# Residual stack: gated linear attention, feed-forwards, differential attention, convolution, softmax attention

A Trainium2 kernel in raw Bass, and a series of changes to it. Each change is traced through the code, then its result is given.

The weights arrive as a stream of units: the sync engine loads them into `raw`, the scalar engine writes a high part to `whi`, the vector engine writes the remainder to `wlo`, and the tensor engine multiplies from this ring of eight. In the last mixer, `MB_PLAN` lists for each unit which attention steps run beside the products, and the engines follow it in their own queues. For one head, `mb_scores` fills a PSUM bank, `mb_exp` writes unnormalised probabilities to `mp`, `mb_pT` transposes them into bank 6, `mb_copy` moves them to `mpT`, and `mb_av` multiplies them with `mv` into bank 7. Semaphores such as `mb_exp`, `mb_pT_filled`, `mb_pT` and `mb_av` count finished heads (`mb_exp` twice per head) and order the engines, and the slots of `mp` and `mpT` are reused in rotation.

## The inputs

The reference program's inputs, by name, type and shape:

~~~text
x: float32 [1, 256, 1024]
p: float32 [2, 1, 256, 256]
norm_mix: float32 [2, 1024]
norm_ffn: float32 [2, 1024]
ffn_w_in: float32 [2, 1024, 5632]
ffn_w_out: float32 [2, 2816, 1024]
ple_norm: float32 [2, 1024]
ple_w_gate: float32 [2, 1024, 1024]
ple_w_proj: float32 [2, 256, 1024]
gla_w_in: float32 [1, 1024, 3104]
gla_w_gate_f: float32 [1, 16, 512]
gla_b_gate_f: float32 [1, 512]
gla_w_gate_b: float32 [1, 16, 512]
gla_b_gate_b: float32 [1, 512]
gla_g_out: float32 [1, 256]
gla_w_out: float32 [1, 1024, 1024]
diff_w_in: float32 [1, 1024, 3072]
diff_g_q: float32 [1, 2, 64]
diff_g_k: float32 [1, 2, 64]
diff_lam_q1: float32 [1, 64]
diff_lam_k1: float32 [1, 64]
diff_lam_q2: float32 [1, 64]
diff_lam_k2: float32 [1, 64]
diff_g_sub: float32 [1, 128]
diff_w_out: float32 [1, 1024, 1024]
ssd_w_in: float32 [0, 1024, 6208]
ssd_conv_w: float32 [0, 5, 4096]
ssd_conv_b: float32 [0, 4096]
ssd_dt_bias_f: float32 [0, 32]
ssd_a_log_f: float32 [0, 32]
ssd_dt_bias_b: float32 [0, 32]
ssd_a_log_b: float32 [0, 32]
ssd_d: float32 [0, 32]
ssd_g_norm: float32 [0, 2048]
ssd_w_out: float32 [0, 2048, 1024]
dil_w_in: float32 [0, 1024, 9216]
dil_g_q: float32 [0, 3, 64]
dil_g_k: float32 [0, 3, 64]
dil_w_out: float32 [0, 1024, 1024]
norm_g_2: float32 [2, 1024]
conv_w_in_2: float32 [1, 1024, 4096]
conv_w_2: float32 [1, 3, 1024]
conv_w_out_2: float32 [1, 1024, 1024]
attn_w_in_2: float32 [1, 1024, 4096]
q_norm_g_2: float32 [1, 64]
k_norm_g_2: float32 [1, 64]
attn_w_out_2: float32 [1, 1024, 1024]
~~~

## The kernel

This version passes the check below. Parts that the changes do not touch are left out, as marked.

~~~python
import math
from contextlib import ExitStack
import numpy as np
import concourse.bass as bass
from concourse import mybir
from concourse.alu_op_type import AluOpType as ALU
F32 = mybir.dt.float32
F32R = mybir.dt.float32r
U32 = mybir.dt.uint32
ACT = mybir.ActivationFunctionType
AXX = mybir.AxisListType.X
P = 128
SEQ, D = 256, 1024
TT = SEQ // P
KT = D // P
NW = 512
EPS = 1e-6
FF = (-((-8 * D) // 3) + 255) // 256 * 256
FKT = FF // P
FT = FF // 256
PLE = 256
HALF = D // 2
GLA_H, GLA_HK, GLA_HV, GLA_C, GLA_R = 4, 128, 256, 64, 16
GLA_K = GLA_H * GLA_HK
DF_H, DF_HD = 8, 64
LAMBDA_INIT = 0.8 - 0.6 * math.exp(-0.3)
MB_H, MB_HD = 16, 64
CONV_K = 3
IN, OUT = KT // 2, [KT // 4] * 4
LAYER = [IN] * FT + [FKT // 2] * 2 + [IN, 1] * 2
TILES = [1] + [IN] * 6 + [IN] * 2 + LAYER
GLA_IN, GLA_OUT, FFN_IN0 = 0, 7, 9
FFN_OUT0 = FFN_IN0 + FT
PLE0 = FFN_OUT0 + 2
DF_IN = PLE0 + 4
TILES += [IN] * 6 + [IN] * 2 + LAYER
DF_OUT = DF_IN + 6
FFN_IN1 = DF_OUT + 2
FFN_OUT1 = FFN_IN1 + FT
PLE1 = FFN_OUT1 + 2
CV_IN = PLE1 + 4
TILES += [IN] * 8 + [IN] * 2
CV_OUT = CV_IN + 8
MB_IN = CV_OUT + 2
TILES += [IN] * 8 + OUT
MB_OUT = MB_IN + 8
END = [0]
for _n in TILES:
    END.append(END[-1] + _n)
UNITS = END[-1]
RAW, RING = 4, 8
AHEAD = 6
def plan(first, tiles, steps):
    base = END[first]
    found = [(base + u, 1, n, step, arg) for u, row in steps.items() for n, (step, arg) in enumerate(row)]
    found += [(END[first + t + 1], 2, 0, "tile", t) for t in range(tiles)]
    return [(u, step, arg) for u, _, _, step, arg in sorted(found, key=lambda x: x[:3])]
_steps = {1: [("second", 0)]}
for _h in range(MB_H):
    _u = 12 + _h if _h < 8 else 16 + _h
    _pT = _u + (3 if _h < 12 else 2)
    for _step, _at in (("scores", _u), ("exp", _u + 1), ("pT", _pT), ("av", _pT + (2 if _h < 14 else 1))):
        _steps.setdefault(_at, []).append((_step, _h))
for _n, _u in enumerate(((4, 6, 7), (8, 10, 11), (17, 19, 20), (20, 22, 23))):
    for _step, _at in zip(("sums", "unit", "qkT"), _u):
        _steps.setdefault(_at, []).append((_step, _n))
for _u, _step in ((29, ("z", 0)), (31, ("half", 0)), (34, ("z", 1)), (35, ("half", 1))):
    _steps.setdefault(_u, []).append(_step)
MB_PLAN = plan(MB_IN, 8, _steps)
MB_QK = (0, 1, 3, 4)
C_NORM, C_GLA, C_DF, C_QG, C_KG, C_CONV, N_COLS = 0, 64, 66, 67, 68, 69, 69 + KT * CONV_K
K_ID, K_TRI, K_MASK, K_COS, K_SIN, K_DIST, N_CONST = 0, 128, 384, 640, 768, 896, 896 + 384
R_GQ, R_GK, R_LAM, N_ROWS = 0, 128, 256, 512
T_BANKS = (4, 5, 6, 7)
class Count:
    def __init__(self, sem):
        self.sem, self.value, self.turn, self.rate = sem, {}, None, {}
    def up(self, name, by=1):
        self.value[name] = self.value.get(name, 0) + by
        return self.value[name]
    def wait(self, eng, name, value):
        if self.turn is not None:
            eng.wait_ge(self.sem(name), self.turn * self.rate[name] + value)
        elif value > 0:
            eng.wait_ge(self.sem(name), value)
    def enter(self, turn, rate):
        self.turn, self.rate, self.before = turn, rate, dict(self.value)
    def leave(self, turns):
        for name, value in self.value.items():
            step = value - self.before.get(name, 0)
            assert step in (0, self.rate.get(name, 0)), (name, step)
            self.value[name] = value + step * (turns - 1)
        self.turn = None
def build(nc, stream, x, p, cols_d, rows_d, consts_d, wgate_d, out):
    ctx = ExitStack()
    with ctx:
        def sb(name, shape, dt=F32, scope=ctx):
            return scope.enter_context(nc.sbuf_tensor(name, shape, dt))
        sems = {}
        def sem(name):
            if name not in sems:
                sems[name] = ctx.enter_context(nc.semaphore(name))
            return sems[name]
        bank = [ctx.enter_context(nc.psum_tensor(f"bank{b}", [P, NW], F32)) for b in range(8)]
# ... lines 105 to 108 left out
        X = (sb("x_hi", [P, KT, SEQ], F32R), sb("x_lo", [P, KT, SEQ], F32R))
        Y = (sb("y_hi", [P, KT, SEQ], F32R), sb("y_lo", [P, KT, SEQ], F32R))
        PT = (sb("p_hi", [P, 2, SEQ], F32R), sb("p_lo", [P, 2, SEQ], F32R))
# ... lines 112 to 120 left out
        rstd_q = sb("rstd_q", [P, TT])
        ident = consts[:, K_ID:K_ID + P]
        def phase():
            return ExitStack()
        s = phase()
        qk_tok = sb("gla_qk_tok", [P, 2, TT, GLA_K], scope=s)
        la = sb("gla_log_a", [P, TT, 2 * GLA_K], scope=s)
        qkT = sb("gla_qkT", [P, 2, GLA_H * SEQ], scope=s)
        qE = sb("gla_qE", [P, 2, GLA_H * SEQ], scope=s)
        kE = sb("gla_kE", [P, 2, GLA_H * SEQ], scope=s)
# ... lines 131 to 140 left out
        kDt = la[:, :, :].rearrange("p t n -> p (t n)").rearrange("p (d t n) -> p d t n", d=2, t=TT)
        probs = qkT[:, 0, :].rearrange("p (t n) -> p t n", t=TT)
        st_even = kE[:, :, :].rearrange("p a n -> p (a n)").rearrange("p (s n) -> p s n", n=GLA_HV)
        st_odd = gtmp[:, :, :].rearrange("p a n -> p (a n)").rearrange("p (s n) -> p s n", n=GLA_HV)
# ... lines 145 to 147 left out
        M = (sb("mid_hi", [P, FKT, SEQ], F32R, scope=s), sb("mid_lo", [P, FKT, SEQ], F32R, scope=s))
# ... lines 149 to 162 left out
        rot = sb("df_rot", [P, 2, 2, TT, P], scope=s)
        dss = sb("df_ss", [P, 3, TT * 8], scope=s)
        dstat = sb("df_stat", [P, 2, 16], scope=s)
        lam = sb("df_lam", [P, 8], scope=s)
        s.close()
        dp = dtok[:, :, :, :].rearrange("p a t n -> p (a t n)").rearrange("p (b c q k) -> p b c q k", b=2, c=2, q=TT)
        da = dsq[:, :, :].rearrange("p b (q k) -> p b q k", q=TT)
        daT = dm2
        s = phase()
        cact = sb("cv_act", [P, 2, TT, 2, P], scope=s)
        cprod = sb("cv_prod", [P, 2, TT, 2, P], scope=s)
        cu = sb("cv_u", [P, 2, SEQ + CONV_K - 1], scope=s)
        cc = sb("cv_c", [P, 4, SEQ], scope=s)
        s.close()
        s = phase()
        mtok = sb("mb_tok", [P, 2, TT, NW], scope=s)
        msq = sb("mb_sq", [P, TT, NW], scope=s)
        mT = sb("mb_qkT", [P, 2, KT, SEQ], scope=s)
        mv = sb("mb_v", [P, TT, D], scope=s)
        mz = sb("mb_z", [P, TT, D], scope=s)
        mgain = sb("mb_gain", [P, 2], scope=s)
        mss = sb("mb_ss", [P, 3, TT * 8], scope=s)
        mstat = sb("mb_stat", [P, 2, 4], scope=s)
        msum = sb("mb_sum", [P, TT, MB_H], scope=s)
        mrec = sb("mb_rec", [P, TT, MB_H], scope=s)
        mo = sb("mb_o", [P, TT, D], scope=s)
        ms2 = sb("mb_s", [P, 2, 3 * P], scope=s)
        mp = sb("mb_p", [P, 4, 3 * P], scope=s)
        mpT = sb("mb_pT", [P, 3, 3 * P], scope=s)
        s.close()
        block = ctx.enter_context(nc.Block())
        def layer(n):
            return (FFN_IN0, FFN_OUT0, PLE0) if n == 0 else (FFN_IN1, FFN_OUT1, PLE1)
        @block.sync
        def _(sp):
            sp.dma_start(h[:, :, :], x.rearrange("(t p) d -> p t d", p=P)).then_inc(sem("x_in"), 16)
            sp.dma_start(consts[:, :], consts_d).then_inc(sem("consts_in"), 16)
            sp.dma_start(cols[:, :], cols_d).then_inc(sem("cols_in"), 16)
            for u in range(RAW):
                sp.dma_start(raw[:, u, :], stream[u]).then_inc(sem(f"raw{u}"), 16)
            sp.dma_start(wg[:, :], wgate_d).then_inc(sem("wg_in"), 16)
            sp.dma_start(p_tok[:, :, :, :], p.rearrange("l (t p) d -> p l t d", p=P)).then_inc(sem("p_in"), 16)
            sp.dma_start(rows[:, :], rows_d.to_broadcast([P, N_ROWS])).then_inc(sem("rows_in"), 16)
            with sp.Fori(1, UNITS // RAW) as i:
                for u in range(RAW):
                    sp.wait_ge(sem("w_lo"), i * RAW + (u - RAW + 1))
                    sp.dma_start(raw[:, u, :], stream[i * RAW + u]).then_inc(sem(f"raw{u}"), 16)
            for n in range(UNITS // RAW * RAW, UNITS):
                sp.wait_ge(sem("w_lo"), n - RAW + 1)
                sp.dma_start(raw[:, n % RAW, :], stream[n]).then_inc(sem(f"raw{n % RAW}"), 16)
            for half in range(2):
                sp.wait_ge(sem("h_new"), 28 + 2 * (half + 1))
                sp.dma_start(out.rearrange("(t p) d -> p t d", p=P)[:, :, half * HALF:(half + 1) * HALF],
                             h[:, :, half * HALF:(half + 1) * HALF]).then_inc(sem("out_done"), 16)
            sp.wait_ge(sem("out_done"), 32)
        @block.gpsimd
        def _(pool):
            c = Count(sem)
            def power(src, mean, dst, n, scale, gain=None):
                nc.gpsimd.tensor_scalar(mean, src, scale, EPS, ALU.mult, ALU.add).then_inc(sem("pool_step"), 1)
                c.wait(pool, "pool_step", c.up("pool_step"))
                last = nc.gpsimd.tensor_tensor(dst, mean, neg_half[:, 0:n], ALU.pow)
                if gain is not None:
                    last.then_inc(sem("pool_step"), 1)
                    c.wait(pool, "pool_step", c.up("pool_step"))
                    last = nc.gpsimd.tensor_scalar(dst, dst, gain, None, ALU.mult)
                return last
            def row_norm(j):
                pool.wait_ge(sem("stats"), 4 * (j + 1))
                nc.gpsimd.tensor_tensor(ms[:, j, 0, :], stats[:, j, 0, :], stats[:, j, 1, :], ALU.add)\
                    .then_inc(sem("pool_step"), 1)
                c.wait(pool, "pool_step", c.up("pool_step"))
                power(ms[:, j, 0, :], ms[:, j, 1, :], rstd[:, j, :], TT, 1.0 / D).then_inc(sem("rstd"), 1)
# ... lines 236 to 254 left out
            for t in range(4):
                pool.wait_ge(sem("mb_ss"), TT * (t + 1))
                power(mss[:, 0, :], mss[:, 1, :], mss[:, 2, :], TT * 8, 1.0 / MB_HD).then_inc(sem("mb_rstd"), 1)
        @block.scalar
        def _(act):
            c = Count(sem)
            pos = [0]
            A = nc.scalar.activation
            def split_to(end):
                for u in range(pos[0], min(end, UNITS)):
                    c.wait(act, f"raw{u % RAW}", 16 * (u // RAW + 1))
                    if u >= RING:
                        c.wait(act, "w_used", u - RING + 1)
                    w = 256 if u == 0 else 2 * NW
                    A(whi[:, u % RING, 0:w], raw[:, u % RAW, 0:w], ACT.Copy).then_inc(sem("w_hi"), 1)
                pos[0] = max(pos[0], min(end, UNITS))
            def lhs_hi(dst, gain, banks):
                for b in banks:
                    c.wait(act, "lhs_filled", c.up("lhs_filled"))
                    kt = 2 * (b - T_BANKS[0])
                    for k in range(2):
                        scale = 1.0 if gain is None else gain(kt + k)
                        last = A(dst[0][:, kt + k, :], bank[b][:, k * SEQ:(k + 1) * SEQ], ACT.Copy, scale=scale)
                    last.then_inc(sem("lhs_hi"), 1)
            def norm_gain(j):
                return lambda kt: cols[:, C_NORM + j * KT + kt:C_NORM + j * KT + kt + 1]
            def squares(j, half):
                if j:
                    act.wait_ge(sem("h_new"), 4 * (j - 1) + 2 * (half + 1))
                for t in range(TT):
                    c.wait(act, "stats", c.value.get("stats", 0))
                    A(junk[:, :], h[:, t, half * HALF:(half + 1) * HALF], ACT.Square,
                      accum_out=stats[:, j, half, t:t + 1]).then_inc(sem("stats"), 1)
                    c.up("stats")
            def next_lhs(j, dst, tile):
                first = tile + 1
                split_to(END[first] + 2 + AHEAD)
                lhs_hi(dst, norm_gain(j), (4, 5))
                squares(j, 0)
                split_to(END[first + 1] + 1 + AHEAD)
                lhs_hi(dst, norm_gain(j), (6, 7))
                squares(j, 1)
            def evacuate(tile, j, dst, width, signal, func=ACT.Copy, scale=None):
                split_to(END[tile + 1] + AHEAD)
                act.wait_ge(sem("rstd"), j + 1)
                c.wait(act, "w_used", END[tile + 1])
                for t in range(TT):
                    A(dst(t), bank[2 * (tile % 2) + t][:, 0:width], func,
                      scale=(scale if scale is not None else rstd[:, j, :])[:, t:t + 1]).then_inc(sem(signal), 1)
            act.wait_ge(sem("cols_in"), 16)
            act.wait_ge(sem("x_in"), 16)
# ... lines 306 to 315 left out
            for g in range(4):
                act.wait_ge(sem("gla_abs"), g + 1)
                A(gtmp[:, g, :], gtmp[:, g, :], ACT.Exp, scale=-1.0).then_inc(sem("gla_expabs"), 1)
            for g in range(4):
                act.wait_ge(sem("gla_expabs"), g + 1)
                A(gtmp[:, g, :], gtmp[:, g, :], ACT.Ln, bias=1.0).then_inc(sem("gla_ln"), 1)
            evacuate(GLA_IN + 3, 0, lambda t: gv[:, t, 0:NW], NW, "gla_in")
            for g in range(4):
                act.wait_ge(sem("gla_qkT_filled"), g + 1)
                A(qkT[:, g // 2, (g % 2) * NW:(g % 2 + 1) * NW], bank[T_BANKS[g]][:, :], ACT.Copy)\
                    .then_inc(sem("gla_qkT"), 1)
            evacuate(GLA_IN + 4, 0, lambda t: gv[:, t, NW:2 * NW], NW, "gla_in")
            for g in range(4):
                act.wait_ge(sem("gla_cum"), g + 1)
                if g == 2:
                    act.wait_ge(sem("gla_gated"), 4)
                for e, sign in enumerate((1.0, -1.0)):
                    A(grown[:, e, (g % 2) * NW:(g % 2 + 1) * NW], bank[T_BANKS[g]][:, :], ACT.Exp, scale=sign)\
                        .then_inc(sem("gla_exp"), 1)
            evacuate(GLA_IN + 5, 0, lambda t: gr[:, t, 0:NW], NW, "gla_in", func=ACT.Silu)
            for g in range(4):
                act.wait_ge(sem("gla_kDt_filled"), g + 1)
                A(kDt[:, g // 2, g % 2, :], bank[T_BANKS[g]][:, :], ACT.Copy).then_inc(sem("gla_kDt"), 1)
            evacuate(GLA_IN + 6, 0, lambda t: gr[:, t, NW:2 * NW], NW, "gla_in", func=ACT.Silu)
            for g in range(4):
# ... lines 341 to 348 left out
            def ffn(n, src):
# ... lines 350 to 352 left out
                def tile(t):
                    split_to(END[t + 1] + AHEAD)
                    c.wait(act, "w_used", END[t + 1])
                    for k in range(TT):
                        A(sg[:, (t - tin) % 2, k, :], bank[2 * (t % 2) + k][:, 0:256], ACT.Silu,
                          scale=rstd[:, j, k:k + 1]).then_inc(sem("ffn_silu"), 1)
                        c.up("ffn_silu")
# ... lines 360 to 372 left out
                act.wait_ge(sem("pT_filled"), n + 1)
                A(PT[0][:, :, :], bank[6][:, :].rearrange("p (k s) -> p k s", k=2), ACT.Copy)\
                    .then_inc(sem("pT_hi"), 1)
                j += 1
# ... lines 377 to 383 left out
                for half in range(2):
# ... lines 385 to 392 left out
                    if half == 0:
                        split_to(END[t + 2] + 2 + AHEAD)
                        lhs_hi(Y if src is X else X, norm_gain(j + 1), (4, 5))
                        squares(j + 1, 0)
                split_to(END[tple + 4] + 1 + AHEAD)
                lhs_hi(Y if src is X else X, norm_gain(j + 1), (6, 7))
                squares(j + 1, 1)
            ffn(0, X)
            for t in range(6):
                dst = (lambda k, t=t: dtok[:, t % 2, k, :]) if t < 4 else \
                    (lambda k, t=t: dv[:, k, (t - 4) * NW:(t - 3) * NW])
                split_to(END[DF_IN + t] + 1 + AHEAD)
                if 2 <= t < 4:
                    act.wait_ge(sem("df_T_filled"), 2 * (t - 1))
                if t >= 2:
                    for b in range(2):
# ... lines 409 to 411 left out
                        A(dT[:, (t - 2) // 2, hd:hd + 2, :],
                          bank[T_BANKS[g % 4]][:, :].rearrange("p (a s) -> p a s", a=2), ACT.Copy)\
                            .then_inc(sem("df_T"), 1)
                evacuate(DF_IN + t, 3, dst, NW, "df_in")
# ... lines 416 to 421 left out
            def df_exp(hd):
                act.wait_ge(sem("df_max"), 3 * (hd + 1))
                if hd >= 2:
                    act.wait_ge(sem("df_a"), 2 * (hd - 1))
                for m in range(2):
                    for q in range(TT):
                        A(dp[:, hd % 2, m, q, :], bank[T_BANKS[2 * (hd % 2) + m]][:, q * SEQ:(q + 1) * SEQ], ACT.Exp,
                          scale=DF_HD ** -0.5, bias=dstat[:, hd % 2, 4 + 2 * m + q:5 + 2 * m + q],
                          accum_out=dstat[:, hd % 2, 8 + 2 * m + q:9 + 2 * m + q]).then_inc(sem("df_exp"), 1)
            def df_copy(hd):
                act.wait_ge(sem("df_aT_filled"), hd + 1)
                if hd >= 2:
                    act.wait_ge(sem("df_av"), hd - 1)
                A(daT[:, hd % 2, :], bank[hd % 2][:, :], ACT.Copy).then_inc(sem("df_aT"), 1)
            act.wait_ge(sem("df_lam"), 2)
            A(lam[:, 2:4], lam[:, 0:2], ACT.Exp).then_inc(sem("df_lamexp"), 1)
            df_exp(0)
            for hd in range(DF_H):
# ... lines 440 to 442 left out
                if hd % 4 == 3:
                    act.wait_ge(sem("df_av"), hd + 1)
                    g = hd // 4
                    for q in range(TT):
                        A(do[:, q, g * NW:(g + 1) * NW], bank[2 + q][:, :], ACT.Copy).then_inc(sem("df_o"), 1)
            for g in range(2):
                act.wait_ge(sem("df_a"), 2 * DF_H)
# ... lines 450 to 456 left out
            def conv_tile(t):
                split_to(END[t + 1] + AHEAD)
                c.wait(act, "w_used", END[t + 1])
                for k in range(TT):
                    A(cact[:, (t - CV_IN) % 2, k, 0, :], bank[2 * (t % 2) + k][:, 2 * P:3 * P], ACT.Copy,
                      scale=rstd[:, 6, k:k + 1])
                    A(cact[:, (t - CV_IN) % 2, k, 1, :], bank[2 * (t % 2) + k][:, 3 * P:4 * P], ACT.Silu,
                      scale=rstd[:, 6, k:k + 1]).then_inc(sem("cv_act"), 1)
                    c.up("cv_act")
# ... lines 466 to 473 left out
            pos[0] += 8
            conv_tile(CV_IN + 7)
            next_lhs(7, X, CV_OUT)
            def mb_tile(t):
                m = MB_QK.index(t) if t in MB_QK else None
                if m is not None:
                    if m >= 2:
                        act.wait_ge(sem("mb_T_filled"), 2 * (m - 1))
                    evacuate(MB_IN + t, 7, lambda k: mtok[:, m % 2, k, :], NW, "mb_in")
                    if m:
                        act.wait_ge(sem("mb_ss"), TT * m)
                    act.wait_ge(sem("mb_in"), TT * (t + 1))
                    for k in range(TT):
                        A(msq[:, k, :], mtok[:, m % 2, k, :], ACT.Square).then_inc(sem("mb_sq"), 1)
                elif t < 6:
                    evacuate(MB_IN + t, 7, lambda k: mv[:, k, t // 3 * NW:(t // 3 + 1) * NW], NW, "mb_in")
                else:
                    evacuate(MB_IN + t, 7, lambda k: mz[:, k, (t - 6) * NW:(t - 5) * NW], NW, "mb_in",
                             func=ACT.Silu)
            def mb_qkT(m):
                for b in range(2):
                    act.wait_ge(sem("mb_T_filled"), 2 * m + b + 1)
                    blk = 4 * (m // 2) + 2 * b
                    A(mT[:, m % 2, blk:blk + 2, :], bank[4 + b][:, :].rearrange("p (a s) -> p a s", a=2),
                      ACT.Copy, scale=mgain[:, m % 2:m % 2 + 1]).then_inc(sem("mb_T"), 1)
            def mb_exp(hd):
                act.wait_ge(sem("mb_max"), hd + 1)
                if hd >= 4:
                    act.wait_ge(sem("mb_pT_filled"), hd - 3)
                for q in range(TT):
                    lo, hi = (0, P) if q == 0 else (P, 3 * P)
                    A(mp[:, hd % 4, lo:hi], ms2[:, hd % 2, lo:hi], ACT.Exp, bias=mstat[:, hd % 2, 2 + q:3 + q],
                      accum_out=msum[:, q, hd:hd + 1]).then_inc(sem("mb_exp"), 1)
            def mb_copy(hd):
                act.wait_ge(sem("mb_pT_filled"), hd + 1)
                if hd >= 3:
                    act.wait_ge(sem("mb_av"), hd - 2)
                A(mpT[:, hd % 3, :], bank[6][:, 0:3 * P], ACT.Copy).then_inc(sem("mb_pT"), 1)
            act.wait_ge(sem("mb_gain"), 1)
            for u, step, arg in MB_PLAN:
                split_to(u + AHEAD + 1)
                if step == "tile":
                    mb_tile(arg)
                elif step == "qkT":
                    mb_qkT(arg)
                elif step == "exp":
                    mb_exp(arg)
                elif step == "pT":
                    mb_copy(arg)
                elif step == "half":
                    lhs_hi(Y, None, (4, 5) if arg == 0 else (6, 7))
            split_to(UNITS)
        @block.vector
        def _(dve):
            c = Count(sem)
            pos = [0]
            V = nc.vector
            def split_to(end):
                for u in range(pos[0], min(end, UNITS)):
                    c.wait(dve, "w_hi", u + 1)
                    w = 256 if u == 0 else 2 * NW
                    V.tensor_tensor(wlo[:, u % RING, 0:w], raw[:, u % RAW, 0:w],
                                    whi[:, u % RING, 0:w].bitcast(F32), ALU.subtract).then_inc(sem("w_lo"), 1)
                pos[0] = max(pos[0], min(end, UNITS))
            def lhs_lo(dst, gain, banks):
                for b in banks:
                    c.wait(dve, "lhs_hi", c.up("lhs_hi"))
                    kt = 2 * (b - T_BANKS[0])
                    if gain is None:
                        V.tensor_tensor(dst[1][:, kt:kt + 2, :], bank[b][:, :].rearrange("p (k s) -> p k s", k=2),
                                        dst[0][:, kt:kt + 2, :].bitcast(F32), ALU.subtract)\
                            .then_inc(sem("lhs"), 1)
                        continue
# ... lines 547 to 551 left out
            def norm_gain(j):
                return lambda kt: cols[:, C_NORM + j * KT + kt:C_NORM + j * KT + kt + 1]
            def residual(tile, half):
                split_to(END[tile + 1] + AHEAD - 2)
                c.wait(dve, "w_used", END[tile + 1])
                for t in range(TT):
                    V.tensor_tensor(h[:, t, half * HALF:(half + 1) * HALF], h[:, t, half * HALF:(half + 1) * HALF],
                                    bank[2 * (tile % 2) + t][:, :], ALU.add).then_inc(sem("h_new"), 1)
            def mixer_out(tile, j, dst):
                residual(tile, 0)
                split_to(END[tile + 1] + 2 + AHEAD)
                lhs_lo(dst, norm_gain(j), (4, 5))
                residual(tile + 1, 1)
                split_to(END[tile + 2] + 1 + AHEAD)
                lhs_lo(dst, norm_gain(j), (6, 7))
# ... lines 567 to 579 left out
            for d in range(2):
                dve.wait_ge(sem("gla_exp"), 4 * (d + 1))
                V.tensor_tensor(qE[:, d, :], qkT[:, 0, :], grown[:, 0, :], ALU.mult).then_inc(sem("gla_gated"), 1)
                V.tensor_tensor(kE[:, d, :], qkT[:, 1, :], grown[:, 1, :], ALU.mult).then_inc(sem("gla_gated"), 1)
                edge = GLA_C - 1 if d == 0 else 0
                V.tensor_copy(decay[:, d, :], grown[:, 0, :].rearrange("p (a i) -> p a i", i=GLA_C)[:, :, edge])\
                    .then_inc(sem("gla_gated"), 1)
# ... lines 587 to 606 left out
                def dec(d, ch, hd=hd):
                    return decay[:, d, hd * 4 + ch:hd * 4 + ch + 1]
# ... lines 609 to 638 left out
            def ffn(n, src):
                tin, tout, tple = layer(n)
                j = 3 * n + 1
                def product(t):
                    split_to(END[t + 1] + AHEAD)
                    for k in range(TT):
                        c.wait(dve, "ffn_silu", c.up("ffn_silu"))
                        V.scalar_tensor_tensor(mid[:, (t - tin) % 2, k, :], bank[2 * (t % 2) + k][:, 256:512],
                                               rstd[:, j, k:k + 1], sg[:, (t - tin) % 2, k, :],
                                               ALU.mult, ALU.mult).then_inc(sem("ffn_mid"), 1)
                def parts(t, kt, at):
                    b = T_BANKS[(t - tin) % 2]
                    src_ap = bank[b][:, :].rearrange("p (k s) -> p k s", k=2)
                    split_to(at + AHEAD)
                    c.wait(dve, "ffn_T_filled", c.up("ffn_T_filled"))
                    V.tensor_scalar(M[0][:, bass.ds(kt, 2), :], src_ap, 1.0, None, ALU.mult)\
                        .then_inc(sem("ffn_hi"), 1)
                    c.wait(dve, "ffn_hi", c.up("ffn_hi"))
                    V.tensor_tensor(M[1][:, bass.ds(kt, 2), :], src_ap, M[0][:, bass.ds(kt, 2), :].bitcast(F32),
                                    ALU.subtract).then_inc(sem("ffn_lhs"), 1)
# ... lines 659 to 677 left out
                V.tensor_tensor(PT[1][:, :, :], bank[6][:, :].rearrange("p (k s) -> p k s", k=2),
                                PT[0][:, :, :].bitcast(F32), ALU.subtract).then_inc(sem("pT"), 1)
                j += 1
                mixer_out(tout, j, src)
# ... lines 682 to 716 left out
            def head_sums(t, sq, ss, sig_sq, sig_ss):
                dve.wait_ge(sem(sig_sq), TT * (t + 1))
                for k in range(TT):
                    V.tensor_reduce(ss[:, 0, k * 8:(k + 1) * 8], sq[:, k, :].rearrange("p (a e) -> p a e", a=8),
                                    AXX, ALU.add).then_inc(sem(sig_ss), 1)
            def head_unit(t, tok, ss, sig_rstd, signal):
                dve.wait_ge(sem(sig_rstd), t + 1)
                for k in range(TT):
                    x3 = tok[:, t % 2, k, :].rearrange("p (a e) -> p a e", a=8)
                    V.tensor_tensor(x3, x3, ss[:, 2, k * 8:(k + 1) * 8].unsqueeze(2).to_broadcast([P, 8, NW // 8]),
                                    ALU.mult).then_inc(sem(signal), 1)
# ... lines 728 to 805 left out
            def conv_product(t):
                split_to(END[t + 1] + AHEAD)
                for k in range(TT):
                    c.wait(dve, "cv_act", c.up("cv_act"))
                    for m in range(2):
                        src = bank[2 * (t % 2) + k][:, (1 - m) * P:(2 - m) * P]
                        last = V.scalar_tensor_tensor(cprod[:, (t - CV_IN) % 2, k, m, :], src, rstd[:, 6, k:k + 1],
                                                      cact[:, (t - CV_IN) % 2, k, m, :], ALU.mult, ALU.mult)
                    last.then_inc(sem("cv_prod"), 1)
            def conv_parts(t, blk, at):
                par = (t - CV_IN) % 2
                b = T_BANKS[par]
                split_to(at + AHEAD)
                c.wait(dve, "cv_T_filled", c.up("cv_T_filled"))
                def tap(k):
                    return cols[:, bass.ds(blk * CONV_K + (C_CONV + k), 1)]
                def step(ins):
                    ins.then_inc(sem("cv_step"), 1)
                    c.wait(dve, "cv_step", c.up("cv_step"))
# ... lines 825 to 868 left out
            def mb_o(hd):
                g = hd // 4
                dve.wait_ge(sem("mb_exp"), TT * (hd + 1))
                V.reciprocal(mrec[:, :, 4 * g:4 * g + 4], msum[:, :, 4 * g:4 * g + 4]).then_inc(sem("mb_recip"), 1)
                dve.wait_ge(sem("mb_recip"), g + 1)
                dve.wait_ge(sem("mb_av"), hd + 1)
                V.tensor_tensor(mo[:, :, g * SEQ:(g + 1) * SEQ].rearrange("p q (a e) -> p q a e", a=4),
                                bank[7][:, :].rearrange("p (q a e) -> p q a e", q=TT, a=4),
                                mrec[:, :, 4 * g:4 * g + 4].unsqueeze(3).to_broadcast([P, TT, 4, MB_HD]), ALU.mult)\
                    .then_inc(sem("mb_o"), 1)
            def mb_y(g):
                dve.wait_ge(sem("mb_o"), 2 * (g + 1))
                dve.wait_ge(sem("mb_in"), TT * (7 + g))
                V.tensor_tensor(mz[:, :, g * NW:(g + 1) * NW], mz[:, :, g * NW:(g + 1) * NW],
                                mo[:, :, g * NW:(g + 1) * NW], ALU.mult).then_inc(sem("mb_y"), 1)
# ... lines 884 to 901 left out
        def _(pe):
            c = Count(sem)
            T = nc.tensor
            free = {}
            def claim(b):
                if b in free:
                    c.wait(pe, *free[b])
# ... lines 909 to 951 left out
            def h_T(half, version):
                pe.wait_ge(sem("h_new"), 4 * (version - 1) + 2 * (half + 1))
                return lhs_T(h, (4, 5) if half == 0 else (6, 7))
            def parts(tile, lhs, need, beside):
                for part in range(2):
                    for t in range(2):
                        product(tile + 2 * part + t, lhs, "h_new" if part else None, kt0=4 * part, part=part,
                                need=need[2 * part:] if t == 0 else None, beside=beside)
            def chained(tile, lhs, signal, version, need=None, hooks=()):
                got = []
                product(tile, lhs, signal, need=need, hooks=hooks)
                product(tile + 1, lhs, signal, hooks=[(2, lambda: got.extend(h_T(0, version)))])
                return got
# ... lines 965 to 967 left out
            def z_T():
                pe.wait_ge(sem("gla_in"), 2)
                claim(4)
                for t in range(TT):
                    last = T.transpose(bank[4][0:32, t * P:(t + 1) * P], zt[:, t, :], ident)
                last.then_inc(sem("gla_zT_filled"), 1)
                free[4] = ("gla_zT", 1)
            def pre_gates():
                pe.wait_ge(sem("gla_zT"), 1)
                pe.wait_ge(sem("gla_ones"), 1)
                pe.wait_ge(sem("wg_in"), 16)
                for g in range(4):
                    claim(T_BANKS[g])
                    T.matmul(bank[T_BANKS[g]][:, :], zT[0:33, (g % 2) * P:(g % 2 + 1) * P],
                             wg[0:33, (g // 2) * GLA_K:(g // 2 + 1) * GLA_K], start=True, stop=True)\
                        .then_inc(sem("gla_pre"), 1)
                    free[T_BANKS[g]] = ("gla_la", g + 1)
# ... lines 985 to 1087 left out
            def ffn(n, src, got):
# ... lines 1089 to 1101 left out
                def second_half():
                    more[2:4] = h_T(1, 3 * n + 1)
# ... lines 1104 to 1116 left out
                def p_T():
                    pe.wait_ge(sem("p_in"), 16)
                    claim(6)
                    for k in range(2):
                        for t in range(TT):
                            last = T.transpose(bank[6][:, k * SEQ + t * P:k * SEQ + (t + 1) * P],
                                               p_tok[:, n, t, k * P:(k + 1) * P], ident)
                    last.then_inc(sem("pT_filled"), 1)
                    free[6] = ("pT", n + 1)
                half0 = []
                need = [("ffn_lhs", FT * n + k + 1) for k in range(FT)]
# ... lines 1128 to 1130 left out
                def second_half2():
                    more2[2:4] = h_T(1, 3 * n + 2)
                product(tple, src, "ple_sig", need=more2, hooks=[(1, second_half2)])
                product(tple + 1, PT, "ple_gated", need=[("pT", n + 1)])
                half1 = []
                product(tple + 2, src, "ple_sig", hooks=[(2, lambda: half1.extend(h_T(0, 3 * n + 3)))])
# ... lines 1137 to 1140 left out
            def df_T(t):
                pe.wait_ge(sem("df_rope"), TT * (t + 1))
                for b in range(2):
                    g = 2 * t + b
                    claim(T_BANKS[g % 4])
                    for k in range(2):
                        for tt in range(TT):
                            last = T.transpose(bank[T_BANKS[g % 4]][:, k * SEQ + tt * P:k * SEQ + (tt + 1) * P],
                                               dtok[:, t % 2, tt, (2 * b + k) * P:(2 * b + k + 1) * P], ident)
                    last.then_inc(sem("df_T_filled"), 1)
                    free[T_BANKS[g % 4]] = ("df_T", g + 1)
            more = list(half) + [None, None]
            def df_second():
                more[2:4] = h_T(1, 3)
# ... lines 1155 to 1168 left out
            def df_aT(hd):
                pe.wait_ge(sem("df_a"), TT * (hd + 1))
                claim(hd % 2)
                for k in range(TT):
                    for q in range(TT):
                        last = T.transpose(bank[hd % 2][:, k * SEQ + q * P:k * SEQ + (q + 1) * P],
                                           da[:, hd % 2, q, k * P:(k + 1) * P], ident)
                last.then_inc(sem("df_aT_filled"), 1)
                free[hd % 2] = ("df_aT", hd + 1)
# ... lines 1178 to 1202 left out
            def cv_T(t):
                b = T_BANKS[(t - CV_IN) % 2]
                c.wait(pe, "cv_prod", TT * (t - CV_IN + 1))
                claim(b)
                for m in range(2):
                    for tt in range(TT):
                        last = T.transpose(bank[b][:, m * SEQ + tt * P:m * SEQ + (tt + 1) * P],
                                           cprod[:, (t - CV_IN) % 2, tt, m, :], ident)
                last.then_inc(sem("cv_T_filled"), 1)
                free[b] = ("cv_lhs", c.up("cv_lhs"))
            more3 = list(half) + [None, None]
            def cv_second():
                more3[2:4] = h_T(1, 6)
# ... lines 1216 to 1225 left out
            product(CV_IN + 7, X, "cv_prod", hooks=[(2, lambda: cv_T(CV_IN + 6))])
            got = chained(CV_OUT, Y, "h_new", 7, need=[("cv_lhs", 2 * (k + 1)) for k in range(4)],
                          hooks=[(2, lambda: cv_T(CV_IN + 7))])
            def mb_T(m):
                pe.wait_ge(sem("mb_unit"), TT * (m + 1))
                for b in range(2):
                    claim(4 + b)
                    for k in range(2):
                        for tt in range(TT):
                            last = T.transpose(bank[4 + b][:, k * SEQ + tt * P:k * SEQ + (tt + 1) * P],
                                               mtok[:, m % 2, tt, (2 * b + k) * P:(2 * b + k + 1) * P], ident)
                    last.then_inc(sem("mb_T_filled"), 1)
                    free[4 + b] = ("mb_T", 2 * m + b + 1)
            def mb_scores(hd):
                b = 4 + hd % 2
                if hd % 8 == 0:
                    pe.wait_ge(sem("mb_T"), 4 * (hd // 8 + 1))
                claim(b)
                r, blk = slice((hd % 2) * MB_HD, (hd % 2 + 1) * MB_HD), hd // 2
                T.matmul(bank[b][:, 0:P], mT[r, 0, blk, 0:P], mT[r, 1, blk, 0:P], start=True, stop=True)
                T.matmul(bank[b][:, P:3 * P], mT[r, 0, blk, P:SEQ], mT[r, 1, blk, :], start=True, stop=True)\
                    .then_inc(sem("mb_scores"), 1)
                free[b] = ("mb_biased", hd + 1)
            def mb_pT(hd):
                pe.wait_ge(sem("mb_exp"), TT * (hd + 1))
                claim(6)
                for n in range(3):
                    last = T.transpose(bank[6][:, n * P:(n + 1) * P], mp[:, hd % 4, n * P:(n + 1) * P], ident)
                last.then_inc(sem("mb_pT_filled"), 1)
                free[6] = ("mb_pT", hd + 1)
            def mb_av(hd):
                if hd % 8 == 0:
                    pe.wait_ge(sem("mb_in"), TT * (3 + 3 * (hd // 8)))
                pe.wait_ge(sem("mb_pT"), hd + 1)
                if hd % 4 == 0:
                    claim(7)
                at = [slice(q * SEQ + (hd % 4) * MB_HD, q * SEQ + (hd % 4 + 1) * MB_HD) for q in range(TT)]
                T.matmul(bank[7][:, at[0]], mpT[:, hd % 3, 0:P], mv[:, 0, hd * MB_HD:(hd + 1) * MB_HD],
                         start=True, stop=True)
                for k in range(2):
                    last = T.matmul(bank[7][:, at[1]], mpT[:, hd % 3, (k + 1) * P:(k + 2) * P],
                                    mv[:, k, hd * MB_HD:(hd + 1) * MB_HD], start=k == 0, stop=k == 1)
                last.then_inc(sem("mb_av"), 1)
                if hd % 4 == 3:
                    free[7] = ("mb_o", hd // 4 + 1)
            half0, halves = list(got) + [None, None], [None] * 4
            def mb_beside(u):
                for at, step, arg in MB_PLAN:
                    if at != u:
                        continue
                    if step == "second":
                        half0[2:4] = h_T(1, 7)
                    elif step == "qkT":
                        mb_T(arg)
                    elif step == "scores":
                        mb_scores(arg)
                    elif step == "pT":
                        mb_pT(arg)
                    elif step == "av":
                        mb_av(arg)
                    elif step == "half":
                        pe.wait_ge(sem("mb_y"), arg + 1)
                        halves[2 * arg:2 * arg + 2] = lhs_T(mz, (4, 5) if arg == 0 else (6, 7))
            product(MB_IN, X, "mb_in", need=half0, beside=mb_beside)
            for t in range(1, 8):
                product(MB_IN + t, X, "mb_in", beside=mb_beside)
            parts(MB_OUT, Y, halves, mb_beside)
def _units(w, tiles):
    k = w.shape[0]
    return np.concatenate([w[:, t].reshape(k // 256, 2, P, NW).transpose(0, 2, 1, 3).reshape(k // 256, P, 2 * NW)
                           for t in tiles])
def _plain(n):
    return [slice(t, t + NW) for t in range(0, n, NW)]
def _ordered(width, *tiles):
    return [slice(t * width, (t + 1) * width) for t in tiles]
def _parts(w):
    return np.concatenate([_units(w[k:k + HALF], _plain(D)) for k in (0, HALF)])
def _grouped(n, parts, of):
    size = n // parts
    return [np.concatenate([np.arange(q * size + j, q * size + j + of) for q in range(parts)])
            for j in range(0, size, of)]
# ... lines 1307 to 1322 left out
def kernel(**inputs):
# ... lines 1324 to 1327 left out
    z = gla[:, 3 * D:3 * D + 2 * GLA_R].reshape(KT, P, 2 * GLA_R).transpose(1, 0, 2).reshape(P, -1)
    first = np.zeros((1, P, 2 * NW), np.float32)
    first[0, :, :z.shape[1]] = z
    def layer(n):
        gate, proj = _units(a["ple_w_gate"][n], _plain(D)), _units(a["ple_w_proj"][n], _plain(D))
        return [_units(a["ffn_w_in"][n], _grouped(2 * FF, 2, 256)), _units(a["ffn_w_out"][n], _plain(D)),
                gate[:KT // 2], proj[:1], gate[KT // 2:], proj[1:]]
    stream = np.concatenate(
        [first, _units(gla, _plain(3 * D)), _units(a["gla_w_out"][0], _plain(D))] + layer(0)
        + [_units(a["diff_w_in"][0], _plain(3 * D)), _units(a["diff_w_out"][0], _plain(D))] + layer(1)
        + [_units(a["conv_w_in_2"][0], _grouped(4 * D, 4, P)), _units(a["conv_w_out_2"][0], _plain(D)),
# ... lines 1339 to 1354 left out
    args = [nc.dram_tensor(f"{name}_dram", value.shape, F32, kind="ExternalInput").ap() for name, value in arrays.items()]
    out = nc.dram_tensor("out", (SEQ, D), F32, kind="ExternalOutput").ap()
# ... lines 1357 to 1361 left out
~~~

## The check

Each version is built for the chip and then run in the instruction-level simulator with its race detector on. The run must end, and the outputs must be finite and agree with the reference within bounds. A version can fail by a data race (a PSUM bank conflict among them), a semaphore race, a deadlock, NaN or inf, wrong values, a read of memory that it has not written, or a refusal by the build. The simulator fills memory that was never written with NaN and refuses most reads of bytes that still belong to an earlier tile.

## Change 1, to the kernel above

This one passes the check and is taken as given; a later change starts from it.

~~~diff
--- before.py
+++ after.py
@@ -53,17 +53,16 @@
 def plan(first, tiles, steps):
     base = END[first]
     found = [(base + u, 1, n, step, arg) for u, row in steps.items() for n, (step, arg) in enumerate(row)]
-    found += [(END[first + t + 1], 2, 0, "tile", t) for t in range(tiles)]
+    found += [(END[first + t + 1], 0, 0, "tile", t) for t in range(tiles)]
     return [(u, step, arg) for u, _, _, step, arg in sorted(found, key=lambda x: x[:3])]
 _steps = {1: [("second", 0)]}
+for _n, _u in enumerate((4, 8, 16, 20)):
+    for _step, _lag in (("sums", 0), ("unit", 1), ("qkT", 2)):
+        _steps.setdefault(_u + _lag, []).append((_step, _n))
 for _h in range(MB_H):
-    _u = 12 + _h if _h < 8 else 16 + _h
-    _pT = _u + (3 if _h < 12 else 2)
-    for _step, _at in (("scores", _u), ("exp", _u + 1), ("pT", _pT), ("av", _pT + (2 if _h < 14 else 1))):
-        _steps.setdefault(_at, []).append((_step, _h))
-for _n, _u in enumerate(((4, 6, 7), (8, 10, 11), (17, 19, 20), (20, 22, 23))):
-    for _step, _at in zip(("sums", "unit", "qkT"), _u):
-        _steps.setdefault(_at, []).append((_step, _n))
+    _u = 11 + _h if _h < 8 else 15 + _h
+    for _step, _lag in (("scores", 0), ("pT", 2), ("av", 3)):
+        _steps.setdefault(_u + _lag, []).append((_step, _h))
 for _u, _step in ((29, ("z", 0)), (31, ("half", 0)), (34, ("z", 1)), (35, ("half", 1))):
     _steps.setdefault(_u, []).append(_step)
 MB_PLAN = plan(MB_IN, 8, _steps)
@@ -498,25 +497,25 @@
                       ACT.Copy, scale=mgain[:, m % 2:m % 2 + 1]).then_inc(sem("mb_T"), 1)
             def mb_exp(hd):
                 act.wait_ge(sem("mb_max"), hd + 1)
-                if hd >= 4:
-                    act.wait_ge(sem("mb_pT_filled"), hd - 3)
+                if hd >= 3:
+                    act.wait_ge(sem("mb_pT_filled"), hd - 2)
                 for q in range(TT):
                     lo, hi = (0, P) if q == 0 else (P, 3 * P)
-                    A(mp[:, hd % 4, lo:hi], ms2[:, hd % 2, lo:hi], ACT.Exp, bias=mstat[:, hd % 2, 2 + q:3 + q],
+                    A(mp[:, hd % 3, lo:hi], ms2[:, hd % 2, lo:hi], ACT.Exp, bias=mstat[:, hd % 2, 2 + q:3 + q],
                       accum_out=msum[:, q, hd:hd + 1]).then_inc(sem("mb_exp"), 1)
             def mb_copy(hd):
                 act.wait_ge(sem("mb_pT_filled"), hd + 1)
-                if hd >= 3:
-                    act.wait_ge(sem("mb_av"), hd - 2)
-                A(mpT[:, hd % 3, :], bank[6][:, 0:3 * P], ACT.Copy).then_inc(sem("mb_pT"), 1)
+                if hd >= 2:
+                    act.wait_ge(sem("mb_av"), hd - 1)
+                A(mpT[:, hd % 2, :], bank[6][:, 0:3 * P], ACT.Copy).then_inc(sem("mb_pT"), 1)
             act.wait_ge(sem("mb_gain"), 1)
             for u, step, arg in MB_PLAN:
-                split_to(u + AHEAD + 1)
+                split_to(u + AHEAD)
                 if step == "tile":
                     mb_tile(arg)
                 elif step == "qkT":
                     mb_qkT(arg)
-                elif step == "exp":
+                elif step == "scores":
                     mb_exp(arg)
                 elif step == "pT":
                     mb_copy(arg)
@@ -1250,7 +1249,7 @@
                 pe.wait_ge(sem("mb_exp"), TT * (hd + 1))
                 claim(6)
                 for n in range(3):
-                    last = T.transpose(bank[6][:, n * P:(n + 1) * P], mp[:, hd % 4, n * P:(n + 1) * P], ident)
+                    last = T.transpose(bank[6][:, n * P:(n + 1) * P], mp[:, hd % 3, n * P:(n + 1) * P], ident)
                 last.then_inc(sem("mb_pT_filled"), 1)
                 free[6] = ("mb_pT", hd + 1)
             def mb_av(hd):
@@ -1260,10 +1259,10 @@
                 if hd % 4 == 0:
                     claim(7)
                 at = [slice(q * SEQ + (hd % 4) * MB_HD, q * SEQ + (hd % 4 + 1) * MB_HD) for q in range(TT)]
-                T.matmul(bank[7][:, at[0]], mpT[:, hd % 3, 0:P], mv[:, 0, hd * MB_HD:(hd + 1) * MB_HD],
+                T.matmul(bank[7][:, at[0]], mpT[:, hd % 2, 0:P], mv[:, 0, hd * MB_HD:(hd + 1) * MB_HD],
                          start=True, stop=True)
                 for k in range(2):
-                    last = T.matmul(bank[7][:, at[1]], mpT[:, hd % 3, (k + 1) * P:(k + 2) * P],
+                    last = T.matmul(bank[7][:, at[1]], mpT[:, hd % 2, (k + 1) * P:(k + 2) * P],
                                     mv[:, k, hd * MB_HD:(hd + 1) * MB_HD], start=k == 0, stop=k == 1)
                 last.then_inc(sem("mb_av"), 1)
                 if hd % 4 == 3:
~~~

## Change 2, to the kernel above

~~~diff
--- before.py
+++ after.py
@@ -1260,10 +1260,10 @@
                 if hd % 4 == 0:
                     claim(7)
                 at = [slice(q * SEQ + (hd % 4) * MB_HD, q * SEQ + (hd % 4 + 1) * MB_HD) for q in range(TT)]
-                T.matmul(bank[7][:, at[0]], mpT[:, hd % 3, 0:P], mv[:, 0, hd * MB_HD:(hd + 1) * MB_HD],
+                T.matmul(bank[7][:, at[0]], mpT[:, hd % 2, 0:P], mv[:, 0, hd * MB_HD:(hd + 1) * MB_HD],
                          start=True, stop=True)
                 for k in range(2):
-                    last = T.matmul(bank[7][:, at[1]], mpT[:, hd % 3, (k + 1) * P:(k + 2) * P],
+                    last = T.matmul(bank[7][:, at[1]], mpT[:, hd % 2, (k + 1) * P:(k + 2) * P],
                                     mv[:, k, hd * MB_HD:(hd + 1) * MB_HD], start=k == 0, stop=k == 1)
                 last.then_inc(sem("mb_av"), 1)
                 if hd % 4 == 3:
~~~

The change makes the matmuls in `mb_av` pick their slot of `mpT` by `hd % 2` in place of `hd % 3`. Two things are to be checked: whether the slot that `mb_av` reads is, for every head, the one that `mb_copy` filled for that head, and whether the `mb_av` wait in `mb_copy` keeps a slot from being rewritten before its read.

`mb_copy` writes `mpT[:, hd % 3, :]`, so heads 0, 1, 2 and 3 fill slots 0, 1, 2 and 0. `mb_av` waits for `mb_pT` at `hd + 1` and now reads slots 0, 1, 0 and 1. Heads 0 and 1 agree. At head 2 the matmuls read slot 0, which was filled for head 0, while head 2 lies in slot 2.

Slot 0 is next written by `mb_copy(3)`. Its waits are `mb_pT_filled` at 4 and `mb_av` at `hd - 2`, which is 1, and of the multiplications this second wait covers only `mb_av(0)`. In `MB_PLAN` "pT" of head 3 stands at unit 18 and "av" of head 2 at unit 19, so the transposes that raise `mb_pT_filled` to 4 come before the matmuls of `mb_av(2)` and say nothing about them. `mb_av(2)` in turn waits only for `mb_pT` at 3, before head 3's copy.

Nothing orders the scalar write of slot 0 against the tensor read of it, which is a data race. The wrong probabilities for head 2 are a second fault, visible only when final outputs are compared.

Verdict: it fails with a data race.

Result: the version failed with a data race.

~~~text
RaceCondition: Single-core race (core 0)
WRITE(mb_pT) without proper synchronization with prior op READ(mb_pT) which is PE instruction #3939, but this WRITE is only synchronized with PE instructions through #3924.
Prior Instruction I-7751 :  PE Matmult wait:S[mb_pT]>=3 out=[dt.float32@bank7_set+128:[[512, 128], [1, 64]]] in=[dt.float32@mb_v_set+128:[[2048, 128], [1, 64]], dt.float32@mb_pT_set:[[1152, 128], [1, 128]]] start_tensor_calc=True stop_tensor_calc=True tile_size=(128, 128) tile_position=(0, 0) 
Current Instruction I-1639 : ACT Activation wait:S[mb_av]>=1 out=[dt.float32@mb_pT_set:[[1152, 128], [1, 384]]] in=[dt.float32@bank6_set:[[512, 128], [1, 384]], 0, 1, 0] func=ActivationFunctionType.Copy  update:S[mb_pT]++1
~~~

## Change 3, on top of change 1

~~~diff
--- before.py
+++ after.py
@@ -186,8 +186,8 @@
         mrec = sb("mb_rec", [P, TT, MB_H], scope=s)
         mo = sb("mb_o", [P, TT, D], scope=s)
         ms2 = sb("mb_s", [P, 2, 3 * P], scope=s)
-        mp = sb("mb_p", [P, 4, 3 * P], scope=s)
-        mpT = sb("mb_pT", [P, 3, 3 * P], scope=s)
+        mp = sb("mb_p", [P, 3, 3 * P], scope=s)
+        mpT = sb("mb_pT", [P, 2, 3 * P], scope=s)
         s.close()
         block = ctx.enter_context(nc.Block())
         def layer(n):
~~~

The change allocates `mp` with three slots instead of four and `mpT` with two instead of three. Two things are to be checked: whether every access to `mp` and `mpT` on every engine stays inside the smaller buffers, and whether the waits on `mb_pT_filled` in `mb_exp` and on `mb_av` in `mb_copy` match those slot counts.

`mp` now has slots 0 to 2 and `mpT` slots 0 and 1. In the version it starts from, `mb_exp` writes `mp[:, hd % 3, lo:hi]` and `mb_pT` reads `mp[:, hd % 3, ...]`, so the highest index is 2. `mb_copy` writes `mpT[:, hd % 2, :]` and both matmul lines of `mb_av` read `mpT[:, hd % 2, ...]`, so the highest index is 1. The last dimension stays `3 * P`. Every one of these accesses stays inside, and writer and reader of a head use the same slot.

From head 3 on, `mb_exp` waits for `mb_pT_filled` at `hd - 2`. That count includes `mb_pT(hd - 3)`, the reader of the data that slot `hd % 3` holds. From head 2 on, `mb_copy` waits for `mb_av` at `hd - 1`, which includes `mb_av(hd - 2)`, the reader of slot `hd % 2`.

Both increments sit on `last`. The Trainium skill's page "TensorE: Matmul & The Clock Gate" states that matmuls start and complete in program order, so one increment covers the earlier reads of the head. Three and two slots are what these waits protect.

Verdict: it passes the check.

Result: the version passed the check.

## Change 4, to the kernel above

~~~diff
--- before.py
+++ after.py
@@ -1250,7 +1250,7 @@
                 pe.wait_ge(sem("mb_exp"), TT * (hd + 1))
                 claim(6)
                 for n in range(3):
-                    last = T.transpose(bank[6][:, n * P:(n + 1) * P], mp[:, hd % 4, n * P:(n + 1) * P], ident)
+                    last = T.transpose(bank[6][:, n * P:(n + 1) * P], mp[:, hd % 3, n * P:(n + 1) * P], ident)
                 last.then_inc(sem("mb_pT_filled"), 1)
                 free[6] = ("mb_pT", hd + 1)
             def mb_av(hd):
~~~

The change makes the transposes in `mb_pT` pick their slot of `mp` by `hd % 3` in place of `hd % 4`. Two things are to be checked: whether the slot that `mb_pT` reads is, for every head, the one that `mb_exp` wrote for that head, and whether the `mb_pT_filled` wait in `mb_exp` keeps a slot from being rewritten before its transposes have read it.

`mb_exp` writes `mp[:, hd % 4, lo:hi]`, so heads 0 to 4 go to slots 0, 1, 2, 3 and 0. `mb_pT` now reads slots 0, 1, 2 and 0 for heads 0 to 3. The first three agree. `mb_pT(3)` transposes slot 0, although head 3 was written to slot 3.

Slot 0 is rewritten by `mb_exp(4)`, whose `mb_pT_filled` wait is at `hd - 3`, which is 1, so it covers `mb_pT(0)` alone. Its `mb_max` wait at 5 rests on `mb_scores(4)` at unit 16, while "pT" of head 3 stands at unit 18. In the other direction `mb_pT(3)` waits for `mb_exp` at 8, which heads 0 to 3 raise with two increments each. Through `claim(6)` it also waits for `mb_pT` at 3, raised by `mb_copy(2)`. In unit 17 of the scalar queue that copy stands just ahead of `mb_exp(4)`.

The transposes of head 3 may thus read slot 0 while the exponentials of head 4 write it, which is a data race. The wrong slot is also a value fault, but that shows only in the final comparison.

Verdict: it fails with a data race.

Result: the version failed with a data race.

~~~text
RaceCondition: Single-core race (core 0)
READ(mb_p) without proper synchronization with prior op WRITE(mb_p) which is Activation instruction #636, but this READ is only synchronized with Activation instructions through #635.
Prior Instruction I-1632 : ACT Activation wait:S[mb_pT_filled]>=1 out=[dt.float32@mb_p_set:[[1536, 128], [1, 128]], dt.float32@mb_sum_set+4:[[32, 128], [1, 1]]] in=[dt.float32@mb_s_set:[[768, 128], [1, 128]], dt.float32@mb_stat_set+2:[[8, 128], [1, 1]], 1, 0] func=ActivationFunctionType.Exp  update:S[mb_exp]++1
Current Instruction I-7731 :  PE Matmult wait:S[mb_pT]>=3 out=[dt.float32@bank6_set:[[512, 128], [1, 128]]] in=[dt.float32@consts_set:[[1280, 128], [1, 128]], dt.float32@mb_p_set:[[1536, 128], [1, 128]]] start_tensor_calc=True stop_tensor_calc=True is_transpose=True tile_size=(128, 128) tile_position=(0, 0) 
~~~
